# A change to a kernel

A Trainium2 kernel in raw Bass. Each change is traced through the code before it is run; then its result is given, and at the end why.

## The inputs

From the reference program:

~~~python
D_MODEL = 1024
BATCH = 1
SEQ = 512
DEPTH = 1
MEM_LEN = 256
HG_HEADS = 4
HG_KEY_DIM = 128
HG_VAL_DIM = 128
HG_KW = HG_HEADS * HG_KEY_DIM
HG_VW = HG_HEADS * HG_VAL_DIM
HG_CHUNK = 64
ATT_Q_HEADS = 8
ATT_KV_HEADS = 2
ATT_GROUP = ATT_Q_HEADS // ATT_KV_HEADS
ATT_HEAD_DIM = 64
ATT_QW = ATT_Q_HEADS * ATT_HEAD_DIM
ATT_KVW = ATT_KV_HEADS * ATT_HEAD_DIM
WINDOW = 128
ATT_BLOCK = 128
ROPE_THETA = 500000.0
ROT_DIM = ATT_HEAD_DIM // 4
MEM_HEADS = 4
MEM_HEAD_DIM = D_MODEL // MEM_HEADS
D_FF = 2816
CONV_WIDTH = 3
NORM_EPS = 1e-6
IN_SPLITS = (HG_KW, HG_KW, HG_KW, HG_VW, HG_VW, ATT_QW, ATT_KVW, ATT_KVW, D_MODEL, D_MODEL)
IN_COLS = sum(IN_SPLITS)
SPLIT_IDX = [int(c) for c in np.cumsum(IN_SPLITS)[:-1]]
CHUNK = 64
Q_BLOCK = 128
EPS = 1e-6
MLA_HEADS = 8
MLA_NOPE = 64
MLA_ROPE = 32
MLA_V = 64
MLA_Q_RANK = 384
MLA_KV_RANK = 256
ROPE_BASE = 10000.0
MLA_WIDTH = MLA_HEADS * MLA_V
DSA_HEADS = 8
DSA_HEAD_DIM = 64
DSA_WIDTH = DSA_HEADS * DSA_HEAD_DIM
def setup_inputs(seed=0):
    out = dict(first_inputs(seed))
    for name, value in second_inputs(seed + 1).items():
        if name != "x":
            out[name + "_2"] = value
    return out
def setup_inputs(seed=0):
    import zlib
    import numpy as np
    out = dict(_drawn_inputs(seed))
    spreads = {}
    factors = {'norm_mix': 4.625,
     'lower_bounds': 3.299,
     'hg_norm': 6.87,
     'attn_sink': 8.0,
     'norm_mem': 8.0,
     'norm_mem_kv': 8.0,
     'norm_ffn': 3.68,
     'conv_b': 8.0,
     'final_norm': 2.766,
     'norm_g_2': 4.432,
     'g_q_lat_2': 8.0,
     'g_kv_lat_2': 8.0}
    for name, (base, spread) in spreads.items():
        noise = np.random.default_rng([zlib.crc32(name.encode()), seed]).standard_normal(out[name].shape)
        drawn = base * np.exp(spread * noise) if base else spread * noise
        out[name] = __import__('jax').numpy.asarray(drawn.astype(out[name].dtype))
    for name, factor in factors.items():
        out[name] = (out[name] * factor).astype(out[name].dtype)
    return out
~~~

## The kernel

This version passes the check below. Parts that the changes do not touch are left out, as marked.

~~~python
from contextlib import ExitStack
import numpy as np
import concourse.bass as bass
from concourse import mybir
F32, F32R, I32 = mybir.dt.float32, mybir.dt.float32r, mybir.dt.int32
ACT = mybir.ActivationFunctionType
ALU = mybir.AluOpType
AX = mybir.AxisListType
P = 128
S = 512
ST = S // P
D = 1024
DC = D // P
# ... lines 14 to 21 left out
HALF = P // 2
# ... lines 23 to 29 left out
RUN = 32
# ... lines 31 to 33 left out
FF = 2816
FC = FF // P
# ... lines 36 to 40 left out
REL_BUCKETS = 32
REL_MAX = 128
TOEP = 640
# ... lines 44 to 78 left out
    at, n = {}, 0
    for name, count in table:
        at[name] = n
        n += count
    return at, n
def q_turn(c):
    return FIRST["q_turn"] + c if c < 2 else FIRST["q_turn2"] + c - 2
def g_r(c):
    return FIRST["g_rest"] + c - 1 if c else FIRST["g_first"]
# ... lines 88 to 93 stand in the diff
ADDED, _ = running([(n, CHUNKS[n] - 1) for n in NORMS])
TURNED, _ = running([(f"head{h}", 1) for h in range(HG_HEADS)] + [("v_a", 1)] + [(f"mem{h}", 2) for h in range(MEM_HEADS)]
                    + [("v_b", 4)])
SILU, _ = running([("q_r", 4), ("g_r", 4), ("z_a", 4), ("z_b", 4)])
HALF_DONE, _ = running([("rec_mix", DC // 2), ("att_mix", DC // 2), ("uq", 3), ("ukv_k", 3), ("ukv_v", 3),
                        ("a_mix", DC // 2), ("b_mix", DC // 2)])
# ... lines 100 to 104 left out
KINDS = {
    "window": dict(heads=[0, 4, 1, 5, 2, 6, 3, 7], keys=band, per_round=8, banks=1, out="att", group=2),
    "memory": dict(heads=list(range(MEM_HEADS)), keys=lambda i: (0, 2), per_round=4, banks=2, out="mem_out", group=1),
# ... lines 108 to 158 left out
def build(nc, stream, xT, memT, pos, vecs, ident_d, const_r, const_a, const_d, sink_d, relb_d, gvec, x1_d, out_d):
    with ExitStack() as ctx:
        def sem(name):
            return ctx.enter_context(nc.semaphore(name))
        top = [1152]
# ... lines 164 to 167 left out
        def place(name, shape, dt=F32, at=None):
            size = 4 * int(np.prod(shape[1:]))
            off = aligned(size) if at is None else at
            assert off + size <= 229344, (name, off + size)
            if at is None:
                top[0] = off + size
            return nc.alloc_sbuf_tensor_at(name, shape, dt, offset=off)
        hT0 = top[0]
        hT = place("hT", [P, DC, S])
# ... lines 177 to 189 left out
        std = place("std", [P, S])
        rstd0 = aligned()
        rstd = place("rstd", [P, S])
        nt0 = aligned()
        nt = place("nt", [P, 2, S])
# ... lines 195 to 233 left out
        top[0] = gla0
# ... lines 235 to 238 left out
        wx0 = top[0]
# ... lines 240 to 247 left out
        mtA = place("mtA", [P, DC, S], at=qa0 - 4 * 12 * S)
        sgA = place("sgA", [P, 4, S], at=qa0 - 4 * 4 * S)
        mgH = place("mgH", [P, DC, S], F32R, at=qa0)
        mgL = place("mgL", [P, DC, S], F32R, at=wx0)
        top[0] = OVER
# ... lines 253 to 259 stand in the diff
        moH = place("moH", [P, DC, S], F32R)
        moL = place("moL", [P, DC, S], F32R)
        mx = place("mx", [P, 4, S])
        mPT = place("mPT", [P, 2, 2, S])
        nomask = place("nomask", [P, MEM])
        assert top[0] <= wx0 + 4 * DC * S
        top[0] = OVER
        aH = place("aH", [P, FC, S], F32R)
        aL = place("aL", [P, FC, S], F32R)
# ... lines 269 to 276 left out
        sums2 = place("sums2", [P, S], at=1775 * 128)
        top[0] = OVER
# ... lines 279 to 281 left out
        gv = place("gv", [8, TOEP])
        relb = place("relb", [REL_BUCKETS, 8])
# ... lines 284 to 291 left out
        d0 = top[0]
        top[0] = late0
        qlat = place("qlat", [P, 3, S])
# ... lines 295 to 301 left out
        top[0] = d0
# ... lines 303 to 308 left out
        b0 = top[0]
# ... lines 310 to 312 left out
        top[0] = b0
# ... lines 314 to 317 left out
        top[0] = d0
        toep = place("toep", [P, 4, S])
        ybH = place("ybH", [P, 4, S], F32R)
        ybL = place("ybL", [P, 4, S], F32R)
# ... lines 322 to 328 stand in the diff
        ga = place("ga", [P, DC, S], at=nH0)
        yo = place("yo", [P, ST, D], at=nH0 + 4 * DC * S)
# ... lines 331 to 336 stand in the diff
        def u_low(c):
            return uL[:, c, :] if c < 5 else uLx[:, c - 5, :]
        def c_a(name, a, b):
            return cA[:, AT_A[name] + a:AT_A[name] + b]
        def c_r(name, a=0, b=P):
            return cR[:, AT_R[name] + a:AT_R[name] + b]
        def c_d(name, a, b):
            return cD[:, AT_D[name] + a:AT_D[name] + b]
        landed = [sem(f"landed{i}") for i in range(RAW)]
        high_done = sem("high_done")
        split_done = sem("split_done")
        multiplied = sem("multiplied")
        freed = [sem("freed0"), sem("freed1")]
# ... lines 350 to 355 stand in the diff
        ld_x = [sem(f"ld_input{i}") for i in range(DC // 2)]
        half_done = sem("half_done")
        ld_r, st_x1, ld_x1 = sem("ld_r"), sem("st_x1"), sem("ld_x1")
        dve_own = sem("dve_own")
        sq_made, sq_added, sum_done, std_made, r_made = (
            sem(n) for n in ("sq_made", "sq_added", "sum_done", "std_made", "r_made"))
        v_turned = sem("v_turned")
        nt_made, nh_made, nl_made = sem("nt_made"), sem("nh_made"), sem("nl_made")
        sg_made = sem("sg_made")
        x1_made, gained, y_turned = sem("x1_made"), sem("gained"), sem("y_turned")
        y_left, y_right = sem("y_left"), sem("y_right")
        rot_done, rot_used, rotated = sem("rot_done"), sem("rot_used"), sem("rotated")
        f_made, lf_made, lf_turned, lh_made, lft_made, zero_one = (
            sem(n) for n in ("f_made", "lf_made", "lf_turned", "lh_made", "lft_made", "zero_one"))
        dec_done, exp_done, x_made, k_made = (sem(n) for n in ("dec_done", "exp_done", "x_made", "k_made"))
        rep_done, rep_out, kpz_made = sem("rep_done"), sem("rep_out"), sem("kpz_made")
        sc_done, masked, s_made = sem("sc_done"), sem("masked"), sem("s_made")
        cross_done, cross_out, o_done, o_out = (sem(n) for n in ("cross_done", "cross_out", "o_done", "o_out"))
        o_sq, o_sum, o_std, o_diag, o_wide = (sem(n) for n in ("o_sq", "o_sum", "o_std", "o_diag", "o_wide"))
        conv_made, fsg_made = sem("conv_made"), sem("fsg_made")
        a_sc, a_max, a_neg, a_exp, a_prob, a_turn, a_pt, a_pv = (
            sem("a_" + n) for n in ("sc", "max", "neg", "exp", "prob", "turn", "pt", "pv"))
        t_sc, t_relu, t_acc = sem("t_sc"), sem("t_relu"), sem("t_acc")
        gv_done, gv_out = sem("gv_done"), sem("gv_out")
        gains_made, eps_set, uh_made, ul_made = (sem(n) for n in ("gains_made", "eps_set", "uh_made", "ul_made"))
# ... lines 381 to 384 left out
        def _(sp):
            for c in range(0, DC, 2):
                sp.dma_start(hT[:, c:c + 2, :], xT[:, c:c + 2, :]).then_inc(ld_x[c // 2], 16)
# ... lines 388 to 405 left out
        def _(pool):
# ... lines 407 to 409 left out
            def split(r, turn_, n, used):
# ... lines 411 to 413 left out
                pool.tensor_tensor(tick[:, 1:2], tick[:, 0:1], tick[:, 0:1], ALU.add).then_inc(high_done, 1)
                pool.tensor_scalar(wH[:, r % SPL, :], ring[:, r, :], 1.0, 0.0, ALU.mult, ALU.add).then_inc(high_done, 1)
# ... lines 416 to 426 left out
        def _(pe):
            mm = nc.tensor.matmul
# ... lines 429 to 435 left out
            def norm_sum(name, width=S):
                pe.wait_ge(sq_added, ADDED[name] + CHUNKS[name] - 1)
                if NORMS.index(name):
                    pe.wait_ge(std_made, NORMS.index(name))
                mm(bank(7)[:, :width], ones[:, :], sums[:, :width], start=True, stop=True).then_inc(sum_done, 1)
# ... lines 441 to 457 left out
            def project(stage, c0, n, xs, width=S, inputs=None):
                for c in range(c0, c0 + n):
                    out = open_bank(FIRST[stage] + c)[:, :width]
                    for k, x in enumerate(xs):
# ... lines 462 to 465 left out
                        elif inputs is not None and c == c0:
                            pe.wait_ge(nl_made, SPLIT[inputs] + k + 1)
# ... lines 468 to 496 left out
            def rotate(name, n, src, raw, perm, at=None, to=None):
# ... lines 498 to 505 left out
                mm(out, perm, src, start=True, stop=True).then_inc(rot_done, 1)
# ... lines 507 to 525 left out
            def token_scales(heads):
                for h in heads:
                    pe.wait_ge(o_diag, h + 1)
                    mm(bank((5, 6, 7, 4)[h]), ones[:, :], kk[:, 1, h, :], start=True, stop=True).then_inc(o_wide, 1)
            def recurrence(beside):
# ... lines 531 to 558 left out
                def tile_decays(h, i):
# ... lines 560 to 563 left out
                    for d, name in enumerate(("Df", "Db")):
                        for x, low in ((lftH, False), (lftL, True)):
                            for g in range(2):
                                rows = slice(HALF * g, HALF * g + HALF)
# ... lines 568 to 570 left out
                def tile_scores(h, i):
# ... lines 572 to 584 left out
                    mm(pair[3][:, P * LEVELS:], kfb[:, cs], qT[:, h, cs], start=True, stop=True).then_inc(sc_done, 1)
# ... lines 586 to 617 left out
                for n in range(2):
                    pe.wait_ge(spreads, n + 1)
                    mm(bank(6 + n), c_a("pick", 0, P), wide[:, n, :], start=True, stop=True).then_inc(widened, 1)
# ... lines 621 to 657 left out
            def attention(name, terms, value, probs, turned, beside=lambda s: None, tail=lambda n: None):
# ... lines 659 to 686 left out
                def weigh(js):
# ... lines 688 to 690 left out
                    if ST * js[0] % per == 0 and rnd >= ahead:
                        pe.wait_ge(nt_made, k0 + banks * (rnd - ahead + 1))
                    for bk in range(banks):
                        out = bank(6 + (rnd % 2 if banks == 1 else bk))
                        for n_t, (t, qs) in enumerate(kind["serves"]):
                            for j in js:
                                w, rows = value(kind["heads"][j], t, bk)
# ... lines 698 to 776 left out
            def window_terms(h, i, keys):
                rows = slice(64 * (h // 4), 64 * (h // 4) + 64)
                return [(qa[rows, h % 4, P * i:P * i + P], ka[rows, keys])]
            def window_value(h, t, bk):
                rows = slice(64 * (h // 4), 64 * (h // 4) + 64)
                return va[:, t, rows], rows
            def rec_beside(s):
                if s == 0:
                    pe.wait_ge(nl_made, SPLIT["rec"] + 4)
# ... lines 786 to 804 left out
            pe.wait_ge(nl_made, SPLIT["memory"] + DC)
# ... lines 806 to 814 left out
            def mem_terms(h, i, keys):
                if i == 0:
                    for j in (6, 7):
                        out_of_bank(pe, FIRST[f"mem{h}"] + j)
                return [(mq[:, 2 * h + b, P * i:P * i + P], mk[:, 2 * h + b, :]) for b in range(2)]
            def mem_value(h, t, bk):
                return mv[:, t, 256 * h + P * bk:256 * h + P * bk + P], slice(0, P)
            attention("memory", mem_terms, mem_value, mx, mPT, mem_beside)
            project("mem_o", 0, DC, parts(moH, moL, DC), inputs="mem_out")
            project("up", 0, 1, n_parts, inputs="ffn")
            norm_sum("ffn")
            project("up", 1, 2 * FC - 1, n_parts)
            project("down", 0, DC, parts(aH, aL, FC), inputs="hidden")
            u_parts = [(uH[:, k, :], u_low(k)) for k in range(DC)]
            project("q_lat", 0, 1, u_parts, inputs="unscaled")
            pe.wait_ge(sq_added, ADDED["mix2"] + CHUNKS["mix2"] - 1)
            pe.wait_ge(eps_set, 1)
            norm_sum("final")
            mm(bank(6), ones[:, :], sums2[:, :], start=True, stop=False)
# ... lines 834 to 852 stand in the diff
            last.then_inc(rep_done, 1)
            mm(bank(2), c_d("rep_k", 0, P), pk[:, :], start=True, stop=True).then_inc(rep_done, 1)
            mm(bank(3), c_d("rep_r", 0, P), pk[:, :], start=True, stop=True).then_inc(rep_done, 1)
            rotate("second", 0, pk[:, :], FIRST["small"], c_d("rep_p", 0, P), to=6)
            def index_scores(n):
# ... lines 858 to 861 left out
                else:
                    pe.wait_ge(rep_out, 3)
                for g in range(4):
                    rows = slice(32 * g, 32 * g + 32)
# ... lines 866 to 873 stand in the diff
            ql, ck = parts(qlH, qlL, 3), parts(ckH, ckL, 2)
            pe.wait_ge(nl_made, SPLIT["q_lat"] + 3)
            halves("uq", lambda s: 2 * s, 3, 3, ql, lambda s: index_scores(3 + s))
            pe.wait_ge(nl_made, SPLIT["c_kv"] + 2)
# ... lines 878 to 884 left out
            for c in range(2):
                rotate("second", 1 + c, qp[:, c, :], FIRST["uq"] + 4 + c, c_d("perm", 0, P))
# ... lines 887 to 907 left out
            def mla_terms(h, i, keys):
                qs = slice(P * i, P * i + P)
                rows = head_rows(h)
# ... lines 911 to 938 left out
            pe.wait_ge(std_made, NORMS.index("out"))
# ... lines 940 to 950 left out
            for i in (2, 3):
                if i == 3:
                    pe.wait_ge(std_made, NORMS.index("out") + 1)
# ... lines 954 to 957 left out
        def _(act):
            A = nc.scalar.activation
# ... lines 960 to 972 left out
            def copy_out(stage, c, dst, cols=None, scale=1.0):
                b, free = product(stage, c)
                A(dst, b if cols is None else cols(b), ACT.Copy, scale=scale).then_inc(free, 1)
            def squares(name, x, ready, width=S, chunks=None):
                for c in range(CHUNKS[name]) if chunks is None else chunks:
# ... lines 978 to 984 left out
                    A(sq[:, a % 2, :width] if c else sums[:, :width], x[:, c, :], ACT.Square).then_inc(sq_made, 1)
            def deviation(name, width=S):
                i = NORMS.index(name)
                act.wait_ge(sum_done, i + 1)
                if i:
                    act.wait_ge(r_made, i)
                A(std[:, :width], bank(7)[:, :width], ACT.Sqrt, scale=1.0 / (P * CHUNKS[name]), bias=EPS).then_inc(std_made, 1)
# ... lines 992 to 994 left out
            def raw_out(stage, at, k, width=S):
                copy_out(stage, at, vraw[:, k % 2, :width], lambda b: b[:, :width])
            def turned_out(stage, at, k, dst, width=S, scale=1.0, few=P):
                act.wait_ge(v_turned, k + 1)
                copy_out(stage, at, dst, lambda b: b[:, :width].rearrange("p (t k) -> p t k", k=P)[:, :, :few], scale)
            def value_out(stage, j, dst):
                if j in RAW_AT:
                    raw_out(stage, j, TURNED[stage] + RAW_AT.index(j))
                else:
                    c = TURN_AT.index(j)
                    turned_out(stage, j, TURNED[stage] + c, dst[:, :, P * c:P * c + P])
# ... lines 1006 to 1012 stand in the diff
            def sigmoids(stage, chunks):
                for c in chunks:
                    b, _ = product(stage, c)
                    y = SILU[stage] + c
                    if c >= 2:
                        out_of_bank(act, FIRST[stage] + c - 2)
                    A(sgb[:, y % 2, :], b, ACT.Sigmoid).then_inc(sg_made, 1)
            def head_out(h, j):
                stage = f"head{h}"
                if j < 2:
                    b, free = product(stage, j)
                    A(kk[:, j, h, :], b, ACT.Sigmoid).then_inc(free, 1)
                elif j == 2:
# ... lines 1026 to 1028 left out
                    A(sgb[:, h % 2, :], b, ACT.Sigmoid).then_inc(sg_made, 1)
# ... lines 1030 to 1033 left out
            def recurrence(beside):
                two = [x[:, :].rearrange("p (b t) -> p b t", b=2) for x in pair]
                def logs(h):
                    act.wait_ge(f_made, h + 1)
                    A(lg[:, :, :], lf[:, :, :], ACT.Ln).then_inc(lf_made, 1)
                def logs_high(h):
                    act.wait_ge(lf_turned, h + 1)
                    A(lftH[:, :, :, :].rearrange("p d t k -> p (d t k)"), pair[1][:, :], ACT.Copy).then_inc(lh_made, 1)
# ... lines 1042 to 1065 left out
                A(trig[:, 1, :], rest[:, 1, :], ACT.Sin, bias=float(np.pi / 2)).then_inc(waves, 1)
# ... lines 1067 to 1070 left out
                A(sinA[:, :], bank(6), ACT.Copy).then_inc(tables, 1)
# ... lines 1072 to 1075 left out
                for h in range(HG_HEADS):
# ... lines 1077 to 1094 left out
                    if not more:
                        act.wait_ge(o_sum, 1)
                        A(ocol[:, 0:4 * h], bank(3)[:, 0:4 * h], ACT.Sqrt, scale=1.0 / P, bias=EPS).then_inc(o_std, 1)
                    act.wait_ge(o_done, h + 1)
                    A(kk[:, 0, h, :], bank(2), ACT.Square).then_inc(o_sq, 1)
                    A(qT[:, h, :], bank(2), ACT.Copy).then_inc(o_out, 1)
            def last_deviation():
                act.wait_ge(o_sum, 2)
                A(ocol[:, 12:16], bank(4)[:, 0:4], ACT.Sqrt, scale=1.0 / P, bias=EPS).then_inc(o_std, 1)
            def attention(name, probs, turned, dst, sink=False, beside=lambda s: None, tail=lambda n: None):
# ... lines 1105 to 1108 left out
                def exponents(x):
# ... lines 1110 to 1116 left out
                    A(px, px, ACT.Exp, bias=st[:, 1:2], accum_out=st[:, 2:3]).then_inc(a_exp, 1)
                def turned_probs(x):
# ... lines 1119 to 1123 left out
                    A(turned[:, j % 2, a:b, P * i:P * i + P],
                      bank(4 + u % 2)[:, :P * (b - a)].rearrange("p (t q) -> p t q", q=P), ACT.Copy).then_inc(a_pt, 1)
# ... lines 1126 to 1141 left out
            def mix_out(stage, k, sg, before=None):
                if k % 4 < 2:
# ... lines 1144 to 1149 left out
                    bk, free = product(stage, k)
                    A(sg[:, c % ring, :], bk, ACT.Sigmoid).then_inc(free, 1)
            def merge(stage, sg, dst, name, before, beside=lambda p: None):
                for k in range(16):
                    mix_out(stage, k, sg, before)
                    if k % 4 == 1:
                        beside(k // 4)
                    if k % 4 == 1 and k >= 4:
                        for c in (k // 2 - 2, k // 2 - 1):
                            high(name, c, dst[:, c, :])
                for c in (DC - 2, DC - 1):
                    high(name, c, dst[:, c, :])
# ... lines 1162 to 1165 left out
            squares("mix", hT, lambda c: act.wait_ge(ld_x[c // 2], 16))
# ... lines 1167 to 1174 left out
            A(lbs[:, 16:32], lbs[:, 16:32], ACT.Exp).then_inc(lb_exp, 1)
# ... lines 1176 to 1191 left out
            for c in range(4):
# ... lines 1193 to 1197 left out
                A(gs[:, c, :], gr[:, c, :], ACT.Sigmoid).then_inc(sg_made, 1)
# ... lines 1199 to 1201 left out
            attention("window", wx, wPT, attH, sink=True,
                      beside=lambda s: [mix_out("rec_mix", k, sgA) for k in mix_done(s)])
            barrier()
            act.dma_start(memx[:, :, :], memT).then_inc(ld_mem, 16)
            merge("att_mix", sgA, mgH, "merged", "rec_mix",
                  lambda p: squares("memory", memx, lambda c: act.wait_ge(ld_mem, 16), MEM, (2 * p, 2 * p + 1)))
# ... lines 1208 to 1239 left out
            for j in range(FC):
# ... lines 1241 to 1243 left out
                A(sgb[:, j % 2, :], cv[:, j % 2, :], ACT.Sigmoid).then_inc(fsg_made, 1)
                if j >= 1:
                    high("hidden", j - 1, aH[:, j - 1, :])
            high("hidden", FC - 1, aH[:, FC - 1, :])
            act.wait_ge(gains_made, 1)
            for c in range(DC):
                out_of_bank(act, FIRST["down"] + c)
                A(uH[:, c, :], hT[:, c, :], ACT.Copy, scale=g12[:, c:c + 1]).then_inc(uh_made, 1)
                for n, total in ((0, sums), (1, sums2)):
                    a = ADDED["final"] + 2 * (c - 1) + n
                    if c:
                        act.wait_ge(sq_added, a - 1)
                    if c == DC - 1 and n == 0:
                        i = NORMS.index("final")
                        A(warm[:, i:i + 1], ones[:, 0:1], ACT.Sqrt)
                    A(sq[:, a % 2, :] if c else total[:, :], hT[:, c, :], ACT.Square,
                      scale=vcol("final_norm", c) if n else 1.0).then_inc(sq_made, 1)
            act.dma_start(cD[:, :], const_d).then_inc(ld_d, 16)
            act.dma_start(relb[:, :], relb_d).then_inc(ld_d, 16)
# ... lines 1263 to 1275 stand in the diff
            copy_out("q_idx", 1, qi[:, 1, :])
            highs("q_lat", qlH, 3)
            copy_out("small", 0, pk[:, :])
            deviation("c_kv")
            highs("c_kv", ckH, 2)
            sigmoids("z_a", [0])
            act.wait_ge(rep_done, 1)
            A(wtok[:, :, :], bank(4).rearrange("p (t k) -> p t k", k=P)[:, :, 64:64 + IDX_HEADS], ACT.Copy,
              scale=IDXW_SCALE).then_inc(rep_out, 1)
# ... lines 1285 to 1292 stand in the diff
                for half in range(2):
# ... lines 1294 to 1301 stand in the diff
            for s in range(3):
# ... lines 1303 to 1314 stand in the diff
                    copy_out(stage, j, (qb if stage == "q_b" else kb)[:, j, :])
                elif stage == "v_b":
                    value_out(stage, j, vB)
                else:
# ... lines 1319 to 1321 left out
            attention("mla", dx, dPT, yaH, beside=lambda s: [dsa_copy(*item) for item in dsa_done(s)],
# ... lines 1323 to 1325 left out
            def load_bias(h, done):
                act.dma_start(toep[:, h % 4, :], bass.AP(gvec.tensor, h * P * TOEP + P - 1, [[TOEP - 1, P], [1, S]])).then_inc(done, 16)
# ... lines 1328 to 1339 left out
            act.dma_start(hT[:, :, :], x1_d).then_inc(ld_x1, 16)
            merge("b_mix", sgD, mg2H, "merged2", "a_mix")
            squares("out", hT, residual("out2"))
            act.wait_ge(sum_done, NORMS.index("out") + 1)
            A(ycol[:, :], bank(0)[:, :ST], ACT.Sqrt, scale=1.0 / D, bias=EPS).then_inc(std_made, 1)
            act.wait_ge(r_made, NORMS.index("out") + 1)
            for i in range(ST):
                act.wait_ge(y_turned, i + 1)
                A(yo[:, i, S:], bank(OUT_BANK[i][1]), ACT.Copy, scale=ycol[:, i:i + 1]).then_inc(y_right, 1)
        @block.vector
        def _(dve):
# ... lines 1351 to 1361 left out
                g = FIRST[stage] + c
                dve.wait_ge(multiplied, ENDS[g])
                return bank(g % 2), freed[g % 2]
            def open_split(name, c, width=S):
# ... lines 1366 to 1376 stand in the diff
                dve.wait_ge(sq_made, SQUARE[name] + c + 1)
                if a:
                    dve.wait_ge(sq_added, a)
                V.tensor_tensor(sums[:, :width], sums[:, :width], sq[:, a % 2, :width], ALU.add).then_inc(sq_added, 1)
# ... lines 1381 to 1399 stand in the diff
            def silu(stage, chunks, dst, scale=None):
                for c in chunks:
                    dve.wait_ge(sg_made, SILU[stage] + c + 1)
                    b, free = product(stage, c)
                    sg = sgb[:, (SILU[stage] + c) % 2, :]
                    if scale is None:
                        V.tensor_tensor(dst[:, c, :], b, sg, ALU.mult).then_inc(free, 1)
                    else:
                        V.scalar_tensor_tensor(out=dst[:, c, :], in0=b, scalar=scale, in1=sg,
                                               op0=ALU.mult, op1=ALU.mult).then_inc(free, 1)
            def rotate(name, n, x, cos, sin, at=None, to=None):
# ... lines 1411 to 1420 left out
                V.tensor_tensor(x, x, part, ALU.add).then_inc(rotated, 1)
            def residual(stage, name, chunks=range(DC), after=lambda c: None):
                for c in chunks:
                    b, free = product(stage, c)
                    V.tensor_tensor(hT[:, c, :], b, hT[:, c, :], ALU.add).then_inc(free, 1)
# ... lines 1426 to 1447 left out
            def recurrence():
# ... lines 1449 to 1453 left out
                def keys(h):
# ... lines 1455 to 1458 left out
                    V.tensor_tensor(kfb[:, :], kk[:, 0, h, :], kk[:, 1, h, :], ALU.add).then_inc(k_made, 1)
# ... lines 1460 to 1505 left out
                def select(h, i):
# ... lines 1507 to 1516 left out
                    V.tensor_reduce(Sg[:, i, P * i:P * i + P], lev[:, :, :].rearrange("p l t -> p t l"),
                                    AX.X, ALU.add).then_inc(s_made, 1)
# ... lines 1519 to 1523 left out
                def queries(h):
                    dve.wait_ge(sg_made, SILU["q_r"] + h + 1)
                    b, free = product(f"head{h}", 2)
                    V.scalar_tensor_tensor(out=qT[:, h, :], in0=b, scalar=HG_SCALE, in1=sgb[:, h % 2, :],
                                           op0=ALU.mult, op1=ALU.mult).then_inc(free, 1)
# ... lines 1529 to 1586 left out
            def normed_output(h):
                out = open_split("rec", h)
                dve.wait_ge(o_wide, h + 1)
                V.tensor_tensor(out, qT[:, h, :], bank((5, 6, 7, 4)[h]), ALU.mult).then_inc(nt_made, 1)
                if h:
                    low("rec", h - 1, recH, recL)
            def rotary_angles():
# ... lines 1594 to 1601 left out
                src = ang[:, None, :].broadcast_to([P, 2, RUN])
                for piece in (PI_A, PI_B, PI_C):
                    own(V.scalar_tensor_tensor(out=rest[:, :, :], in0=turn[:, :, :], scalar=-piece, in1=src,
                                               op0=ALU.mult, op1=ALU.add))
                    src = rest[:, :, :]
# ... lines 1607 to 1616 left out
            def cosines():
                dve.wait_ge(widened, 2)
                V.tensor_scalar(cosA[:, :], bank(7), vcol("still", 0), None, ALU.add).then_inc(tables, 1)
            def attention(name, x_buf, scale, mask, hi, lo, bias=None, sink=False, gate=None,
                          beside=lambda s: None, tail=lambda n: None):
# ... lines 1622 to 1625 left out
                def row_max(x):
# ... lines 1627 to 1632 left out
                    sx, src, by = x_buf[:, u % 4, :w], bank(2 + u % 2)[:, :w], scale
                    if bias is not None:
                        own(V.scalar_tensor_tensor(out=sx, in0=src, scalar=scale, in1=bias(h, i),
                                                   op0=ALU.mult, op1=ALU.add))
                        src, by = sx, 1.0
# ... lines 1638 to 1656 left out
                for s in range(steps + out_lag + 3):
# ... lines 1658 to 1667 left out
                    if 0 <= y < n and y % per == per - 1:
                        rnd = y // per
                        for bk in range(banks):
# ... lines 1671 to 1673 left out
                            src = bank(6 + (rnd % 2 if banks == 1 else bk))
                            if gate is None:
                                V.tensor_copy(out, src).then_inc(nt_made, 1)
                            else:
                                V.tensor_tensor(out, src, gate[:, c, :], ALU.mult).then_inc(nt_made, 1)
                    y = group * (s - out_lag - 2) + group - 1
                    if 0 <= y < n and y % per == per - 1:
                        for bk in range(banks):
                            low(kind["out"], (y // per) * banks + bk, hi, lo)
            def mix_branch(stage, c, sg, use):
# ... lines 1684 to 1686 left out
                if c % 2:
                    dve.wait_ge(multiplied, ENDS[g])
                else:
                    dve.wait_ge(half_done, HALF_DONE[stage] + p + 1)
                use(c, bank(g % 2), sg[:, c % sg.shape[1], :], freed[g % 2])
# ... lines 1692 to 1703 stand in the diff
                    beside(p)
                    for c in (2 * p, 2 * p + 1):
                        mix_branch(stage, c, sg, use)
                low(name, DC - 1, hi, lo)
            dve.wait_ge(ld_vec, 16)
            accumulate_all("mix")
            inverse("mix")
            norm("mix", hT, "norm_mix", nH, nL)
# ... lines 1712 to 1731 left out
            attention("window", wx, ATT_SCALE, band_mask, attH, attL, sink=True,
                      beside=lambda s: [first_branch("rec_mix", c, sgA, mtA) for c in branches_done(s)],
                      tail=lambda n: first_branch("rec_mix", 6 + n, sgA, mtA))
            barrier()
            def add_memory(p):
# ... lines 1737 to 1743 stand in the diff
                    out = open_split(name, c)
                    out_of_bank(dve, FIRST[stage] + c)
                    V.tensor_scalar(out, hT[:, c, :], vcol(gain, c), None, ALU.mult).then_inc(nt_made, 1)
                    if c:
                        low(name, c - 1, nH, nL)
                return use
            norm("memory", memx, "norm_mem_kv", mnH, mnL, MEM,
                 lambda c: residual("mix_out", "mem", [c // 2 - 2]) if c in (4, 6) else None)
            scale_queries = with_gain("mix_out", "mem", "norm_mem")
            for c in range(2):
                scale_queries(c)
            residual("mix_out", "mem", range(2, DC), scale_queries)
            low("mem", DC - 1, nH, nL)
            own(V.memset(nomask[:, :], 0.0))
            def mem_query(h, b):
                bk, free = product(f"mem{h}", 4 + 2 * b)
                V.tensor_tensor(mq[:, 2 * h + b, :], bk, rstd[:, :], ALU.mult).then_inc(free, 1)
# ... lines 1761 to 1769 left out
            V.tensor_tensor(g12[:, :], vec[:, VEC["final_norm"]:VEC["final_norm"] + DC],
                            vec[:, VEC["norm_g_2"]:VEC["norm_g_2"] + DC], ALU.mult).then_inc(gains_made, 1)
# ... lines 1772 to 1775 left out
            for j in range(FC):
                w = [vcol("conv_w", 3 * j + t) for t in range(3)]
                x, y = gpad[:, j % 2, :], cv[:, j % 2, :]
                b, free = product("up", 2 * j)
                V.tensor_tensor(x[:, 1:S + 1], b, rstd[:, :], ALU.mult).then_inc(free, 1)
# ... lines 1781 to 1783 left out
                V.scalar_tensor_tensor(out=y, in0=x[:, 2:S + 2], scalar=w[2], in1=y,
                                       op0=ALU.mult, op1=ALU.add).then_inc(conv_made, 1)
# ... lines 1786 to 1789 left out
                b, free = product("up", 2 * j + 1)
                V.tensor_tensor(fu[:, j % 2, :], b, sgb[:, j % 2, :], ALU.mult).then_inc(free, 1)
                out_of_bank(dve, FIRST["up"] + 2 * j + 1)
                V.tensor_tensor(out, fu[:, j % 2, :], x[:, 1:S + 1], ALU.mult).then_inc(nt_made, 1)
                if j:
                    low("hidden", j - 1, aH, aL)
            low("hidden", FC - 1, aH, aL)
            V.memset(eps[:, :], EPS).then_inc(eps_set, 1)
            def add_squares(c):
                for n, total in ((0, sums), (1, sums2)):
                    a = ADDED["final"] + 2 * (c - 1) + n
                    dve.wait_ge(sq_made, SQUARE["final"] + 2 * c + n + 1)
                    dve.wait_ge(sq_added, a)
                    V.tensor_tensor(total[:, :], total[:, :], sq[:, a % 2, :], ALU.add).then_inc(sq_added, 1)
            for c in range(DC):
                if c >= 2:
                    add_squares(c - 1)
                b, free = product("down", c)
                V.tensor_tensor(hT[:, c, :], b, hT[:, c, :], ALU.add).then_inc(free, 1)
                dve.wait_ge(uh_made, c + 1)
                V.scalar_tensor_tensor(out=u_low(c), in0=hT[:, c, :], scalar=g12[:, c:c + 1], in1=uH[:, c, :].bitcast(F32),
# ... lines 1811 to 1838 stand in the diff
            inverse("c_kv")
            norm("c_kv", ckv, "g_kv_lat_2", ckH, ckL)
            silu("z_a", [0], za)
            dve.wait_ge(ld_d, 32)
            dve.wait_ge(rep_out, 3)
            rotate("second", 0, kp[:, :], c_d("cos", 0, S), c_d("sin", 0, S), to=6)
            dve.wait_ge(rotated, ROTATE["second"] + 1)
            for g in range(2):
                V.tensor_scalar(kpz[:, g, :], kp[:, :], c_d("parity", g, g + 1), None, ALU.mult).then_inc(kpz_made, 1)
# ... lines 1848 to 1855 left out
            def index_sum(n):
# ... lines 1857 to 1859 left out
                for k in range(4):
                    h, done = 4 * h4 + k, 4 * n + k
                    dve.wait_ge(t_relu, 2 * n + k // 2 + 1)
                    if h:
                        dve.wait_ge(t_acc, done)
# ... lines 1865 to 1875 stand in the diff
                    top_keys(1, r)
                index_sum(n)
            for r in range(6, 10):
                top_keys(1, r)
            for c in range(2):
                rotate("second", 1 + c, qp[:, c, :], c_d("cos", 0, S), c_d("sin", 0, S))
# ... lines 1882 to 1885 left out
            def causal_mask(i):
                return c_d("causal", S - P * (i + 1), S)
# ... lines 1888 to 1895 left out
            attention("mla", dx, MLA_SCALE, causal_mask, yaH, yaL, gate=za, beside=mla_beside,
# ... lines 1897 to 1904 left out
                if h >= 4 and i == 0:
                    dve.wait_ge(ld_late[h - 4], 16)
                return toep[:, h % 4, S - P * (i + 1):]
            attention("dsa", dx, ATT_SCALE, top_mask, ybH, ybL, gate=zb, bias=head_bias,
# ... lines 1909 to 1915 stand in the diff
                V.tensor_tensor(hT[:, c, :], b, hT[:, c, :], ALU.add).then_inc(free, 1)
                out_of_bank(dve, FIRST["out2"] + c)
                V.tensor_scalar(ga[:, c, :], hT[:, c, :], vcol("final_g_2", c), None, ALU.mult).then_inc(gained, 1)
                if 1 <= c < DC - 1:
                    accumulate("out", c)
            dve.wait_ge(std_made, NORMS.index("out") + 1)
            V.reciprocal(ycol[:, :], ycol[:, :]).then_inc(r_made, 1)
            dve.wait_ge(r_made, NORMS.index("out") + 1)
# ... lines 1924 to 1926 left out
def level_constants():
# ... lines 1928 to 1930 left out
    for l in range(LEVELS):
        c = 1 << l
        for b in range(HALF // c):
# ... lines 1934 to 1942 left out
            lo, hi = slice(mid - c, mid), slice(mid, mid + c)
# ... lines 1944 to 1971 left out
def constants_d():
# ... lines 1973 to 1984 left out
    onehot = np.zeros((P, TOEP), np.float32)
    onehot[bucket, np.arange(TOEP)] = 1.0
# ... lines 1987 to 2000 left out
def weight_stream(a):
# ... lines 2002 to 2020 left out
    q_lat, c_kv, k_rope, z_a, q_b, k_b, v_b, z_b, q_idx, k_idx, w_idx, gate_a2, gate_b2 = np.split(w2, cuts, 1)
# ... lines 2022 to 2062 left out
    named.update(conv_w=conv, lower=lower, inv_freq=inv, still=still)
# ... lines 2064 to 2067 left out
def kernel(**inputs):
# ... lines 2069 to 2082 left out
    x1_d = nc.dram_tensor("x1_d", (P, DC, S), F32).ap()
# ... lines 2084 to 2087 left out
~~~

## The check

Each version is built for the chip and then run in the instruction-level simulator with its race detector on. The run must end, and the outputs must be finite and agree with the reference within bounds. A version can fail by a data race, a semaphore race, a deadlock, NaN or inf, wrong values, a read of memory that it has not written, or a refusal by the build. The simulator fills memory that was never written with NaN and refuses most reads of bytes that still belong to an earlier tile. The race detector takes semaphore waits and drains, with what follows from them, as order. Queue order serves between TensorE's matmuls and transposes, except in the row-tile case below; on another engine it does not order a compute instruction's write after an earlier compute instruction's read, whatever the distance. It also counts as data races, when nothing orders them, two engines on one PSUM bank and 32-partition quadrant, reads included; two matmuls from different row tiles of one tiling mode into one bank and quadrant; and two Pool instructions in which different Q7 cores both read or both write the same 16 partitions, the cores being counted from each operand's start partition. A wait on an engine's compute instruction covers its earlier compute instructions. Most reads of SBUF or PSUM bytes last written under another tensor's name are refused, padding included.

## Change 1, to the kernel above

~~~diff
--- before.py
+++ after.py
@@ -88,6 +88,8 @@
 SPLIT, _ = running([("mix", DC), ("rec", 4), ("att", 4), ("merged", DC), ("memory", DC), ("mem", DC),
                     ("mem_out", DC), ("ffn", DC), ("hidden", FC), ("mix2", DC), ("q_lat", 3),
                     ("c_kv", 2), ("y_a", 4), ("y_b", 4), ("merged2", DC)])
+IN_BANKS = {SPLIT[n] + c for n in ("mix", "merged", "memory", "mem", "ffn", "hidden", "mix2", "q_lat", "c_kv", "merged2")
+            for c in range({"hidden": FC, "q_lat": 3, "c_kv": 2}.get(n, DC))}
 NORMS = ["mix", "memory", "mem", "ffn", "final", "mix2", "q_lat", "c_kv", "out"]
 CHUNKS = {n: {"q_lat": 3, "c_kv": 2}.get(n, DC) for n in NORMS}
 SQUARE, _ = running([(n, CHUNKS[n]) for n in NORMS])
@@ -253,7 +255,7 @@
         memx = place("memx", [P, DC, MEM])
         mnH = place("mnH", [P, DC, MEM], F32R)
         mnL = place("mnL", [P, DC, MEM], F32R, at=wx0 + 4 * DC * S)
-        addA = place("addA", [P, 2, S])
+        top[0] += 4 * 2 * S
         mk = place("mk", [P, DC, MEM])
         mv = place("mv", [P, 2, D])
         mq = place("mq", [P, DC, S])
@@ -322,7 +324,6 @@
         mtD = place("mtD", [P, DC, S])
         sgD = place("sgD", [P, 2, S], at=rl0)
         assert top[0] <= b0
-        addD = place("addD", [P, 2, S], at=d0)
         mg2L = place("mg2L", [P, DC, S], F32R, at=b0)
         mg2H = place("mg2H", [P, DC, S], F32R, at=late0 + 4 * 8 * S)
         OUT_BANK = [(2, 3), (4, 5), (6, 1), (7, 0)]
@@ -331,6 +332,8 @@
         pair = [ctx.enter_context(nc.psum_tensor(f"pair{i}", [P, 2 * S], F32)) for i in range(4)]
         def bank(b):
             return pair[b // 2][:, S * (b % 2):S * (b % 2) + S]
+        def split_at(k, width=S):
+            return (bank(4 + k % 2) if k in IN_BANKS else nt[:, k % 2, :])[:, :width]
         def vcol(name, c):
             i = VEC[name] + c
             return vec[:, i:i + 1]
@@ -350,6 +353,7 @@
         phase = sem("phase")
         ld_vec, ld_a, ld_pos, ld_mem, ld_d, ld_toep, st_gvec, st_out = (
             sem(n) for n in ("ld_vec", "ld_a", "ld_pos", "ld_mem", "ld_d", "ld_toep", "st_gvec", "st_out"))
+        scale_out = sem("scale_out")
         ones_set, borders, angles, waves, spreads, widened, tables, lb_diff, lb_exp = (
             sem(n) for n in ("ones_set", "borders", "angles", "waves", "spreads", "widened", "tables", "lb_diff", "lb_exp"))
         ld_late = [sem(f"ld_late{h}") for h in range(4)]
@@ -834,19 +838,18 @@
             mm(bank(6), eps[:, :], sums[:, :], start=False, stop=True).then_inc(sum_done, 1)
             project("q_lat", 1, 2, u_parts)
             project("c_kv", 0, 2, u_parts)
-            pe.wait_ge(ld_d, 32)
-            rows = slice(0, REL_BUCKETS)
-            mm(bank(4)[0:8, :], relb[:, :], c_d("onehot", 0, S)[rows, :], start=True, stop=True)
-            mm(bank(5)[0:8, :TOEP - S], relb[:, :], c_d("onehot", S, TOEP)[rows, :], start=True, stop=True).then_inc(gv_done, 1)
+            def relative_bias(a, b):
+                rows = slice(0, REL_BUCKETS)
+                mm(bank(7)[0:8, :b - a], relb[:, :], c_d("onehot", a, b)[rows, :], start=True, stop=True).then_inc(gv_done, 1)
             project("q_idx", 0, 1, n_parts, inputs="mix2")
+            norm_sum("q_lat")
             project("q_idx", 1, 1, n_parts)
-            norm_sum("q_lat")
+            norm_sum("c_kv")
             project("small", 0, 1, n_parts)
-            norm_sum("c_kv")
             project("z_a", 0, 1, n_parts)
             out_of_bank(pe, FIRST["small"])
-            pe.wait_ge(gv_out, 2)
-            pe.wait_ge(std_made, NORMS.index("final") + 1)
+            pe.wait_ge(nl_made, SPLIT["c_kv"] + 2)
+            pe.wait_ge(ld_d, 32)
             for i in range(ST):
                 cs = slice(P * i, P * i + P)
                 last = nc.tensor.transpose(bank(4)[:, cs], pk[:, cs], ident[:, :])
@@ -866,8 +869,12 @@
                     last = mm(bank(2 + g)[:, :w], qi[rows, h4, P * i:P * i + P], ki[rows, :w], start=True, stop=True)
                 last.then_inc(t_sc, 1)
             project("z_a", 1, 1, n_parts)
+            pe.wait_ge(std_made, NORMS.index("c_kv") + 1)
+            relative_bias(0, S)
             index_scores(0)
             project("z_a", 2, 1, n_parts)
+            pe.wait_ge(gv_out, 1)
+            relative_bias(S, TOEP)
             index_scores(1)
             project("z_a", 3, 1, n_parts)
             index_scores(2)
@@ -1006,7 +1013,7 @@
             def high(name, c, dst, width=S):
                 k = SPLIT[name] + c
                 act.wait_ge(nt_made, k + 1)
-                A(dst, nt[:, k % 2, :width], ACT.Copy).then_inc(nh_made, 1)
+                A(dst, split_at(k, width), ACT.Copy).then_inc(nh_made, 1)
             def highs(name, dst, chunks, width=S):
                 for c in range(chunks):
                     high(name, c, dst[:, c, :], width)
@@ -1263,13 +1270,10 @@
             act.wait_ge(sum_done, NORMS.index("mix2") + 1)
             A(std[:, :], bank(6), ACT.Sqrt, scale=1.0 / D, bias=EPS * EPS).then_inc(std_made, 1)
             act.wait_ge(r_made, NORMS.index("final") + 1)
+            A(sums2[:, :], bank(2), ACT.Copy).then_inc(scale_out, 1)
             A(std[:, :], bank(7), ACT.Sqrt, scale=1.0 / D, bias=EPS).then_inc(std_made, 1)
             highs("mix2", nH, DC)
             squares("q_lat", qlat, lambda c: out_of_bank(act, FIRST["q_lat"] + c))
-            act.wait_ge(gv_done, 1)
-            A(gv[:, :S], bank(4)[0:8, :], ACT.Copy).then_inc(gv_out, 1)
-            A(gv[:, S:], bank(5)[0:8, :TOEP - S], ACT.Copy).then_inc(gv_out, 1)
-            act.wait_ge(gv_out, 2)
             copy_out("q_idx", 0, qi[:, 0, :])
             deviation("q_lat")
             squares("c_kv", ckv, lambda c: out_of_bank(act, FIRST["c_kv"] + c))
@@ -1285,8 +1289,6 @@
             for n, (b, dst) in enumerate(((2, ki), (3, kp))):
                 act.wait_ge(rep_done, 2 + n)
                 A(dst[:, :], bank(b), ACT.Copy).then_inc(rep_out, 1)
-            act.wait_ge(x1_made, DC)
-            act.dma_start(x1_d, hT[:, :, :]).then_inc(st_x1, 16)
             def index_relu(n):
                 w = P * (n // 2 + 2)
                 act.wait_ge(t_sc, n + 1)
@@ -1294,8 +1296,12 @@
                     two = pair[1 + half][:, :].rearrange("p (b t) -> p b t", b=2)[:, :, :w]
                     A(two, two, ACT.Relu, scale=IDX_SCALE).then_inc(t_relu, 1)
             sigmoids("z_a", [1])
+            act.wait_ge(gv_done, 1)
+            A(gv[:, :S], bank(7)[0:8, :], ACT.Copy).then_inc(gv_out, 1)
             index_relu(0)
             sigmoids("z_a", [2])
+            act.wait_ge(gv_done, 2)
+            A(gv[:, S:], bank(7)[0:8, :TOEP - S], ACT.Copy).then_inc(gv_out, 1)
             index_relu(1)
             sigmoids("z_a", [3])
             index_relu(2)
@@ -1303,12 +1309,15 @@
                 for c in (2 * s, 2 * s + 1):
                     copy_out("uq", c, qn[:, c, :] if c < 4 else qp[:, c - 4, :])
                 index_relu(3 + s)
+            act.wait_ge(x1_made, DC)
+            act.dma_start(x1_d, hT[:, :, :]).then_inc(st_x1, 16)
             for c in range(4):
                 copy_out("ukv_k", c, kn[:, c, :])
             for i in range(ST):
                 copy_out("ukv_v", i, vA[:, i, :])
             barrier()
             act.wait_ge(st_x1, 16)
+            act.wait_ge(gv_out, 2)
             act.dma_start(gvec, gv[:, None, :].broadcast_to([8, P, TOEP])).then_inc(st_gvec, 16)
             def dsa_copy(stage, j):
                 if stage in ("q_b", "k_b"):
@@ -1366,11 +1375,11 @@
                 k = SPLIT[name] + c
                 if k >= 2:
                     dve.wait_ge(nl_made, k - 1)
-                return nt[:, k % 2, :width]
+                return split_at(k, width)
             def low(name, c, hi, lo, width=S):
                 k = SPLIT[name] + c
                 dve.wait_ge(nh_made, k + 1)
-                V.tensor_tensor(lo[:, c, :], nt[:, k % 2, :width], hi[:, c, :].bitcast(F32),
+                V.tensor_tensor(lo[:, c, :], split_at(k, width), hi[:, c, :].bitcast(F32),
                                 ALU.subtract).then_inc(nl_made, 1)
             def accumulate(name, c, width=S):
                 a = ADDED[name] + c - 1
@@ -1381,19 +1390,21 @@
             def accumulate_all(name, width=S):
                 for c in range(1, CHUNKS[name]):
                     accumulate(name, c, width)
+            def scale_of(name):
+                return {"memory": bank(2), "q_lat": bank(3), "c_kv": bank(2)}.get(name, rstd)
             def inverse(name, width=S):
                 i = NORMS.index(name)
                 dve.wait_ge(std_made, i + 1)
-                V.reciprocal(rstd[:, :width], std[:, :width]).then_inc(r_made, 1)
+                V.reciprocal(scale_of(name)[:, :width], std[:, :width]).then_inc(r_made, 1)
                 dve.wait_ge(r_made, i + 1)
-            def normed(out, x, gain, c, width=S):
-                return V.scalar_tensor_tensor(out=out, in0=x[:, c, :], scalar=vcol(gain, c), in1=rstd[:, :width],
+            def normed(name, out, x, gain, c, width=S):
+                return V.scalar_tensor_tensor(out=out, in0=x[:, c, :], scalar=vcol(gain, c), in1=scale_of(name)[:, :width],
                                               op0=ALU.mult, op1=ALU.mult)
             def norm(name, x, gain, hi, lo, width=S, beside=lambda c: None):
                 chunks = CHUNKS[name]
                 for c in range(chunks):
                     beside(c)
-                    normed(open_split(name, c, width), x, gain, c, width).then_inc(nt_made, 1)
+                    normed(name, open_split(name, c, width), x, gain, c, width).then_inc(nt_made, 1)
                     if c:
                         low(name, c - 1, hi, lo, width)
                 low(name, chunks - 1, hi, lo, width)
@@ -1692,12 +1703,12 @@
             def first_branch(stage, c, sg, mt):
                 mix_branch(stage, c, sg, lambda c, src, g, free:
                            V.tensor_tensor(mt[:, c, :], src, g, ALU.mult).then_inc(free, 1))
-            def merge(stage, sg, mt, add, name, hi, lo, beside=lambda p: None):
+            def merge(stage, sg, mt, name, hi, lo, beside=lambda p: None):
                 def use(c, src, g, free):
                     out = open_split(name, c)
-                    V.tensor_tensor(add[:, c % 2, :], src, g, ALU.mult).then_inc(free, 1)
+                    V.tensor_tensor(bank(2 + c % 2), src, g, ALU.mult).then_inc(free, 1)
                     out_of_bank(dve, FIRST[stage] + 4 * (c // 2) + 2 + c % 2)
-                    V.tensor_tensor(out, add[:, c % 2, :], mt[:, c, :], ALU.add).then_inc(nt_made, 1)
+                    V.tensor_tensor(out, bank(2 + c % 2), mt[:, c, :], ALU.add).then_inc(nt_made, 1)
                     if c:
                         low(name, c - 1, hi, lo)
                 for p in range(DC // 2):
@@ -1737,7 +1748,7 @@
                 for c in (2 * p, 2 * p + 1):
                     if c:
                         accumulate("memory", c, MEM)
-            merge("att_mix", sgA, mtA, addA, "merged", mgH, mgL, add_memory)
+            merge("att_mix", sgA, mtA, "merged", mgH, mgL, add_memory)
             inverse("memory", MEM)
             def with_gain(stage, name, gain):
                 def use(c):
@@ -1811,28 +1822,25 @@
                                        op0=ALU.mult, op1=ALU.subtract).then_inc(ul_made, 1)
             add_squares(DC - 1)
             dve.wait_ge(std_made, NORMS.index("final") + 1)
-            V.reciprocal(sums2[:, :], std[:, :]).then_inc(r_made, 1)
+            V.reciprocal(bank(2), std[:, :]).then_inc(r_made, 1)
             dve.wait_ge(r_made, NORMS.index("final") + 1)
             def scaled(stage, c, dst):
                 b, free = product(stage, c)
                 V.tensor_tensor(dst[:, c, :], b, sums2[:, :], ALU.mult).then_inc(free, 1)
-            scaled("q_lat", 0, qlat)
             for c in range(DC):
                 V.scalar_tensor_tensor(out=open_split("mix2", c), in0=hT[:, c, :], scalar=g12[:, c:c + 1],
-                                       in1=sums2[:, :], op0=ALU.mult, op1=ALU.mult).then_inc(nt_made, 1)
+                                       in1=bank(2), op0=ALU.mult, op1=ALU.mult).then_inc(nt_made, 1)
                 if c:
                     low("mix2", c - 1, nH, nL)
-                if c in (1, 4):
-                    scaled("q_lat", 1 + c // 4, qlat)
+                if c == 1:
+                    dve.wait_ge(scale_out, 1)
+                if c in (1, 3, 5):
+                    scaled("q_lat", c // 2, qlat)
             low("mix2", DC - 1, nH, nL)
             for c in range(2):
                 scaled("c_kv", c, ckv)
             accumulate_all("q_lat")
             inverse("mix2")
-            for c in range(DC):
-                V.scalar_tensor_tensor(out=hT[:, c, :], in0=hT[:, c, :], scalar=vcol("final_norm", c), in1=rstd[:, :],
-                                       op0=ALU.mult, op1=ALU.mult).then_inc(x1_made, 1)
-            dve.wait_ge(x1_made, DC)
             inverse("q_lat")
             accumulate_all("c_kv")
             norm("q_lat", qlat, "g_q_lat_2", qlH, qlL)
@@ -1865,11 +1873,18 @@
                     V.scalar_tensor_tensor(out=acc, in0=bank(2 + k)[:, :w], scalar=wtok[:, i, h:h + 1],
                                            in1=acc if h else c_d("causal", S - w, S),
                                            op0=ALU.mult, op1=ALU.add).then_inc(t_acc, 1)
+            def final_normed(chunks):
+                for c in chunks:
+                    V.scalar_tensor_tensor(out=hT[:, c, :], in0=hT[:, c, :], scalar=vcol("final_norm", c), in1=rstd[:, :],
+                                           op0=ALU.mult, op1=ALU.mult).then_inc(x1_made, 1)
             index_sum(0)
+            final_normed(range(0, 3))
             silu("z_a", [2], za)
             index_sum(1)
+            final_normed(range(3, 6))
             silu("z_a", [3], za)
             index_sum(2)
+            final_normed(range(6, DC))
             dve.wait_ge(t_acc, 8)
             for n in (3, 4, 5):
                 for r in (2 * n - 6, 2 * n - 5):
@@ -1909,7 +1924,7 @@
                       beside=lambda s: [first_branch("a_mix", c, sgD, mtD) for c in branches_done(s)],
                       tail=lambda n: first_branch("a_mix", 6 + n, sgD, mtD))
             barrier()
-            merge("b_mix", sgD, mtD, addD, "merged2", mg2H, mg2L)
+            merge("b_mix", sgD, mtD, "merged2", mg2H, mg2L)
             dve.wait_ge(ld_x1, 16)
             for c in range(DC):
                 b, free = product("out2", c)
~~~

### Trace

1. The hunks, in order.
- `IN_BANKS`: split indices of mix, merged, memory, mem, ffn, hidden, mix2, q_lat, c_kv and merged2.
- `addA` becomes a gap of the same 4096 bytes; `addD` goes.
- `split_at(k)` gives bank 4 or 5 for `IN_BANKS`, else `nt`.
- New semaphore `scale_out`.
- PE: the relative bias moves from banks 4/5 to bank 7, in two parts. `norm_sum("q_lat")` and `norm_sum("c_kv")` each move one projection earlier. The transposes into bank 4 now wait for `nl_made` of c_kv.
- `high`, `low` and `open_split` use `split_at`.
- ACT: new copy `bank(2)` to `sums2`; the `gv` copies and the `x1_d` store move later.
- DVE: `scale_of` puts the memory and c_kv scales in bank 2 and the q_lat scale in bank 3. `merge` uses banks 2/3 as scratch. The final reciprocal goes to bank 2, the mix2 loop reads it there, and the in-place final norm of `hT` moves between the index sums.

2. Numbers. The split table gives mix 0-7, rec 8-11, att 12-15, merged 16-23, memory 24-31, mem 32-39, mem_out 40-47, ffn 48-55, hidden 56-77, mix2 78-85, q_lat 86-88, c_kv 89-90, y_a 91-94, y_b 95-98, merged2 99-106. In `NORMS`, final is 4, mix2 5, q_lat 6, c_kv 7 and out 8.

3. Can the split banks collide between DVE and ACT? For k=78 DVE writes bank 4, and `high` waits for `nt_made` 79 before it reads. `low` waits for `nh_made` 79 before DVE reads the bank again. DVE meanwhile writes k=79 into bank 5. For k=80 `open_split` waits for `nl_made` 79, which is `low` of 78, so bank 4 is free. At the last one, k=85, `low` waits for `nh_made` 86. The pairing itself is ordered.

4. Operand rules. `low` reads one PSUM operand and one SBUF operand. In `merge` the first op reads `src` in a product bank and `g` in SBUF; the second reads bank 2/3 and `mt` in SBUF. `normed` reads `x` in SBUF and at most one scale bank. The Trainium skill's PSUM page allows at most one PSUM tensor input per VectorE instruction and 4-byte writes. Every form here is fp32 with one such input.

5. Merge scratch, own-engine order. The product goes to `bank(2 + c % 2)` with `.then_inc(free, 1)`, and `out_of_bank(dve, ...)` precedes the read. At c=2 `open_split` waits for `nl_made` through c=0, whose `low` follows the c=0 sum on DVE. That closes reuse. `inverse("memory")` writes bank 2 after c=6 read it; `low` of 6 waited for `nh_made`, which needed that sum's `nt_made`. Closed too.

6. Norm sums. PE writes bank 7 for q_lat after `std_made` 6 and for c_kv after `std_made` 7, each issued by the ACT read of the earlier sum. DVE runs `accumulate_all("c_kv")` after `inverse("q_lat")` (`std_made` 7). ACT runs `squares("c_kv")` after `deviation("q_lat")`. PE reaches the c_kv sum after `q_idx` 1, and needs nothing that follows it. No cycle shows.

7. Bias in bank 7. PE waits for `std_made` 8, so ACT has read the c_kv sum. It writes `[0:8, :512]`; ACT copies after `gv_done` 1. The second matmul waits for `gv_out` 1 and writes 128 columns. ACT takes them after `gv_done` 2, and the DMA waits for `gv_out` 2. Ordered.

8. Moved final norm. `inverse("mix2")` writes `rstd`, while q_lat and c_kv now use banks 3 and 2, so printed code leaves `rstd` alone until `final_normed`. What else is placed at `rstd0` is left out. DVE's mix2 reads of `hT` are complete through `low` and `nh_made`. ACT waits for `x1_made` 8, which DVE reaches after `index_sum(2)`, ahead of index 3, so ACT's later wait cannot starve it.

9. Scale banks against the index part. PE writes banks 2, 3 and 4 only after `nl_made` reaches `SPLIT["c_kv"] + 2` = 91. The last c_kv `low` gives that, and it comes after both scale reads. Closed.

10. The new copy of bank 2. DVE runs `V.reciprocal(bank(2), std[:, :]).then_inc(r_made, 1)`, bringing `r_made` to 5, then `dve.wait_ge(r_made, NORMS.index("final") + 1)`. ACT runs `act.wait_ge(r_made, NORMS.index("final") + 1)`, also 5, then `A(sums2[:, :], bank(2), ACT.Copy).then_inc(scale_out, 1)`. Write before read holds. `sums2` was last read by PE's matmul into bank 6, whose `sum_done` 6 ACT has awaited.

11. What does DVE do while ACT reads bank 2? At c=0 it calls `open_split("mix2", 0)`, k=78, whose wait is `nl_made` 77, DVE's own count from hidden. It then issues the op with `in1=bank(2)`. Nothing there waits for `scale_out` or for any ACT instruction after the copy. At c=1 the op again comes before `low("mix2", 0)`, the first wait on an ACT product (`nh_made` 79). `dve.wait_ge(scale_out, 1)` stands after the c=1 ops.

12. Does ACT perhaps wait for DVE instead? The copy's only gate is `r_made` 5, already met before DVE's c=0 op. So the ACT read and the c=0 and c=1 DVE reads of bank 2, all 128 partitions and 512 columns, have no order either way. From c=2 on `scale_out` covers it. The wait at c=1 protects the reads of `sums2` by `scaled`, not the shared bank. The Trainium skill's PSUM page counts ScalarE and VectorE reads of one bank and quadrant as a collision, and the check counts such reads as a race.

13. Remaining: the neighbours using banks 4/5 during mix, memory and mem are partly left out, so nothing is claimed there.

14. Weighing. The values would be right and no wait cycle is visible. The certain fault is the unordered pair of reads on bank 2, the ACT copy against DVE's mix2 c=0 op, present on every schedule since both are released by `r_made` 5. The forecast is a data race by PSUM bank conflict.

Verdict before the run: it fails with a data race (chance of passing: 4 in 100).

### Result

The version failed with a data race.

~~~text
PsumBankConflict: PSUM bank conflict (core 0): DVE READ(pair1) and the earlier Activation READ(pair1) both use PSUM bank 2, partitions 0-31, and nothing orders them: the earlier instruction is Activation instruction #465 and engine DVE is only synchronized with Activation instructions through #464.
Prior Instruction I-8795 : ACT Activation wait:S[r_made]>=5 out=[dt.float32@sums2_133_set:[[512, 128], [1, 512]]] in=[dt.float32@pair1_set:[[1024, 128], [1, 512]], 0, 1, 0] func=ActivationFunctionType.Copy  update:S[scale_out]++1
Current Instruction I-11560 : DVE TensorScalarPtr wait:S[nl_made]>=77 out=[dt.float32@pair2_set:[[1024, 128], [1, 512]]] in=[dt.float32@hT_49_set:[[4096, 128], [1, 512]], dt.float32@g12_72_set:[[8, 128], [1, 1]], dt.float32@pair1_set:[[1024, 128], [1, 512]]] op0=AluOpType.mult reverse0=False op1=AluOpType.mult reverse1=False apply_transpose=False is_tensor_scalar_addr=False is_scalar_tensor_tensor=True is_tensor_tensor_scan=False negate_second_output=False  update:S[nt_made]++1
~~~

## Trying a fix

Steps 10 to 12 found this. The earlier access is Activation instruction #465, I-8795, the copy of `bank(2)` to `sums2`; DVE's I-11560, `nl_made` 77, is the mix2 c=0 read. DVE is synchronized only through #464, so it needs `scale_out` 1 before its first shared read.

~~~diff
--- before.py
+++ after.py
@@ -1825,4 +1825,5 @@
             V.reciprocal(bank(2), std[:, :]).then_inc(r_made, 1)
             dve.wait_ge(r_made, NORMS.index("final") + 1)
+            dve.wait_ge(scale_out, 1)
             def scaled(stage, c, dst):
                 b, free = product(stage, c)
@@ -1833,6 +1834,4 @@
                 if c:
                     low("mix2", c - 1, nH, nL)
-                if c == 1:
-                    dve.wait_ge(scale_out, 1)
                 if c in (1, 3, 5):
                     scaled("q_lat", c // 2, qlat)
~~~

The wait now precedes both unprotected reads, c=0 and c=1, and still covers every read of `sums2` by `scaled`. The ACT copy needs only `r_made` 5, which DVE supplies before it waits, so no cycle arises. The c_kv reciprocal into bank 2 comes later and is covered as well. What remains is a second fault in the index part, the moved bias or the b_mix merge that this race hid; their printed waits look closed, so passing is likely. Chance of passing: 86 in 100.

The patched version passed the check.

The run confirms that awaiting `scale_out` before the loop removes the race, and that the check shows no second fault in the index part, the bias or the `b_mix` merge; the patched version was not run on a chip. The patch cures the fault and keeps the whole change. It gives up only the overlap of ACT's copy with DVE's c=0 and c=1 ops. Issuing that copy on DVE, with a wait before `scaled`, is another, untried place.

## Why change 1 failed

The deciding rule, from the check and the Trainium skill's PSUM page, is that two engines may not use one bank and quadrant when nothing orders them, reads included.

In the kernel before the change the final reciprocal lay in `sums2` in SBUF, and no engine read a scale from bank 2 here.

A chip would be harmed if the reads overlap, which is likely since `r_made` releases both, though not run: that page measured ScalarE and VectorE reads of one bank and quadrant raising `PSUM_COLLISION`, mostly with wrong data.

The trace in hindsight. The forecast was right, and steps 11 and 12 decided it. Recounted: mix2 starts at 78, c_kv at 89, so the PE wait is 91; `low` of 78 brings `nl_made` to 79. `nh_made` 79, awaited in `low("mix2", 0)`, also covers the ACT copy, so in the failing version the ops from c=2 on were ordered twice. Step 13 left banks 4/5 open for left-out lines, and step 8 left open what else lies at `rstd0`. The patched version keeps those parts of the change, so within the check both doubts are settled.

To carry over. When a value that two engines read moves from SBUF to PSUM, list every access to its bank and check that each pair from two engines in one quadrant is ordered, because two engines' reads of one bank and quadrant can collide even when both follow the write.
